# A change to a kernel

A Trainium2 kernel in raw Bass. Each change is traced through the code before it is run; then its result is given, and at the end why.

## The inputs

From the reference program:

~~~python
D_MODEL = 1024
BATCH = 1
SEQ = 1024
DEPTH = 1
D_MIX = D_MODEL
D_POOL = D_MIX // 2
POOL_WINDOWS = (2, 4, 8, 16)
N_POOL_GROUPS = len(POOL_WINDOWS)
POOL_GROUP = D_POOL // N_POOL_GROUPS
HEAD_DIM = 64
D_ATTN = D_MIX - D_POOL
N_HEADS = D_ATTN // HEAD_DIM
N_KV_HEADS = 2
GQA_GROUP = N_HEADS // N_KV_HEADS
D_KV = N_KV_HEADS * HEAD_DIM
WINDOW = 128
BLOCK = 128
IN_WIDTHS = (D_POOL, D_POOL, D_ATTN, D_KV, D_KV, D_ATTN)
D_IN = sum(IN_WIDTHS)
EPS = 1e-6
NEG_INF = -1e30
CHUNK = 64
Q_BLOCK = 128
H_FOX = 8
H_CHK = 8
W_FOX = H_FOX * HEAD_DIM
W_CHK = H_CHK * HEAD_DIM
LEFT_CHUNKS = 8
MAX_REL = 128
N_REL = 2 * MAX_REL + 1
N_BRANCH = 2
D_FF = 4 * D_MODEL
NEG = -1e30
N_IN = 3 * W_FOX + H_FOX + 3 * W_CHK + N_BRANCH * D_MODEL
SPLITS = tuple(np.cumsum([W_FOX, W_FOX, W_FOX, H_FOX, W_CHK, W_CHK, W_CHK]).tolist())
_drawn_inputs = setup_inputs
def setup_inputs(seed=0):
    out = dict(first_inputs(seed))
    for name, value in second_inputs(seed + 1).items():
        if name != "x":
            out[name + "_2"] = value
    return out
def setup_inputs(seed=0):
    import zlib
    import numpy as np
    out = dict(_drawn_inputs(seed))
    spreads = {}
    factors = {'attn_sinks': 5.432,
     'norm1_2': 8.0,
     'rel_bias_2': 3.264,
     'norm2_2': 3.597,
     'final_norm_2': 2.673}
    for name, (base, spread) in spreads.items():
        noise = np.random.default_rng([zlib.crc32(name.encode()), seed]).standard_normal(out[name].shape)
        drawn = base * np.exp(spread * noise) if base else spread * noise
        out[name] = __import__('jax').numpy.asarray(drawn.astype(out[name].dtype))
    for name, factor in factors.items():
        out[name] = (out[name] * factor).astype(out[name].dtype)
    return out
~~~

## The kernel

This version passes the check below. Parts that the changes do not touch are left out, as marked.

~~~python
import concourse.bass as bass
from concourse import mybir
from contextlib import ExitStack
F32 = mybir.dt.float32
F32R = mybir.dt.float32r
ALU = mybir.AluOpType
ACT = mybir.ActivationFunctionType
EPS = 1e-6
# ... lines 9 to 22 stand in the diff
    def __init__(self, plan, engine, name, urgency, unit=1, slack=0):
        self.engine, self.name, self.urgency, self.unit = engine, name, urgency, unit
        self.slack = slack
        self.steps = []
        self.sem = plan.scope.enter_context(plan.nc.semaphore(name))
        plan.streams.append(self)
    def __call__(self, cost, emit, *after):
        flat, todo = [], list(after)
        while todo:
            a = todo.pop(0)
            if isinstance(a, (list, tuple)):
                todo = list(a) + todo
            elif a is not None:
                flat.append(a)
        s = Step(self, self.unit * (len(self.steps) + 1), cost, emit, flat)
        self.steps.append(s)
        return s
class Plan:
# ... lines 41 to 43 left out
    def merge(self):
        steps = [s for st in self.streams for s in st.steps]
        for s in steps:
            s.late = s.urgency
        best = None
        for n in range(ROUNDS):
            queues = self.forward(n > 0)
            end = max(s.done for s in steps if s.stream.unit == 1)
            if best is None or end < best[0]:
# ... lines 53 to 55 left out
    def backward(self, queues, end):
        users = {}
        last = {}
        for e, q in queues.items():
            for i, s in enumerate(q):
                users.setdefault(s, [])
                if i + 1 < len(q) and e == "tensor":
                    users[s].append((q[i + 1], 0))
                elif s.value < s.stream.unit * len(s.stream.steps):
                    users[s].append((s.stream.steps[s.value // s.stream.unit], 0))
                for d in s.after:
                    users.setdefault(d, []).append((s, delay(d.stream.engine, e) + s.stream.slack))
        for s in sorted(users, key=lambda s: -s.begin):
            done = min([u.late - gap for u, gap in users[s]], default=end)
            s.late = done - (s.cost + 2500 if s.stream.unit == 16 else s.cost)
    def forward(self, ranked):
        queues = {e: [] for e in ("tensor", "vector", "scalar", "gpsimd", "sync")}
        free = dict.fromkeys(queues, 0.0)
        by = {e: [s for s in self.streams if s.engine == e] for e in queues}
        at = {s.name: 0 for s in self.streams}
        wire = port = 0.0
        left = sum(len(s.steps) for s in self.streams)
        for s in self.streams:
            for st in s.steps:
                st.begin = st.done = None
        while left:
            best = None
            for e, streams in by.items():
                mine = None
                for s in streams:
                    i = at[s.name]
# ... lines 87 to 93 stand in the diff
                        t = max(t, d.done + delay(d.stream.engine, e) + s.slack)
                    if st.shared:
                        t = max(t, port - 130)
                    rank = st.late if ranked else st.urgency
                    if mine is None or (t, rank) < mine[:2]:
                        mine = (t, rank, s.name, st, s)
                if mine and (best is None or mine[0] < best[0]):
                    best = (mine[0], e, mine[3], mine[4])
            if best is None:
                stuck = [(s.name, at[s.name], [(d.stream.name, d.value) for d in s.steps[at[s.name]].after
                                               if d.done is None])
                         for s in self.streams if at[s.name] < len(s.steps)]
                raise ValueError("no step can begin: %r" % stuck[:12])
            t, e, st, s = best
            st.begin = t
            if st.shared:
                port = t + st.cost
            if s.unit == 16:
                wire = max(wire, t + 1600) + st.cost
                st.done = wire + 900
                free[e] = t + 430
            else:
                st.done = t + st.cost
                free[e] = st.done
            at[s.name] += 1
            queues[e].append(st)
            left -= 1
        return queues
    def emit(self, engine, queue):
        seen = {}
        for st in queue:
            for d in st.after:
                if seen.get(d.stream.name, 0) < d.value:
                    engine.wait_ge(d.stream.sem, d.value)
                    seen[d.stream.name] = d.value
            st.emit(engine).then_inc(st.stream.sem, st.stream.unit)
def delay(source, sink):
    return 260 if sink == "tensor" else 200 if source == "tensor" or source == sink else 140
class Ring:
    def __init__(self, n):
        self.n, self.next, self.users = n, 0, [[] for _ in range(n)]
    def take(self):
        i = self.next % self.n
        self.next += 1
        old, self.users[i] = self.users[i], []
        return i, old
    def free(self, i, *steps):
        self.users[i] = [s for s in steps if s is not None]
# ... lines 142 to 145 left out
def act(n):
    return 95 + 0.83 * n
def dve_shared(n):
    return Shared(75 + 1.04 * n)
# ... lines 150 to 155 left out
def two_block_kernel(nc, xt, w1, wo1, w2, wfa, wba, wbb, wo2, wup, wdn, poolw, vec, alibi, relb,
# ... lines 157 to 159 left out
    oad = nc.dram_tensor("oa_scratch", (4, 128, 1024), F32, kind="Internal").ap()
    obd = nc.dram_tensor("ob_scratch", (4, 128, 1024), F32, kind="Internal").ap()
    gd = nc.dram_tensor("gate_scratch", (16, 128, 1024), F32, kind="Internal").ap()
    cd = nc.dram_tensor("c_scratch", (64, 128), F32, kind="Internal").ap()
    x2d = nc.dram_tensor("x2_scratch", (2, 128, 8, H), F32, kind="Internal").ap()
    fd = nc.dram_tensor("f_scratch", (7, 128, 14, H), F32, kind="Internal").ap()
    fsd = nc.dram_tensor("fs_scratch", (2, 128, 4, H), F32, kind="Internal").ap()
    with ExitStack() as scope:
        P = Plan(nc, scope)
# ... lines 169 to 190 left out
        Hh, Hl = named["Hh"], named["Hl"]
        Wh = sb(scope, "Wh", [128, 2, 1024], F32R)
        Wl = sb(scope, "Wl", [128, 2, 1024], F32R)
        Wr = sb(scope, "Wr", [128, 3, 1024])
# ... lines 195 to 226 left out
        T = named
        xa, C, y, xb, xe = T["xa"], T["C"], T["y"], T["xb"], T["xe"]
        acc, hb = T["acc"], T["hb"]
        def ps(name):
            return scope.enter_context(nc.psum_tensor(name, [128, H], F32))
        S = [ps("S%d" % i) for i in range(2)]
        TB = [ps("T%d" % i) for i in range(2)]
        PV = ps("PV")
        DB = [ps("D%d" % i) for i in range(3)] + S
        s_ring, t_ring, d_ring, pv_ring = Ring(2), Ring(2), Ring(3), Ring(1)
        ident = cst[:, 0:128]
        ones = cst[:, 128:256]
        pe_norm = Stream(P, "tensor", "pe_norm", 0)
# ... lines 240 to 245 left out
        a_sq = Stream(P, "scalar", "act_squares", 1)
# ... lines 247 to 251 left out
        a_w = Stream(P, "scalar", "act_weights", 5)
        v_norm = Stream(P, "vector", "dve_norm", 0)
# ... lines 254 to 261 left out
        v_w = Stream(P, "vector", "dve_weights", 5)
# ... lines 263 to 265 left out
        d_w = [Stream(P, "sync", "dma_w%d" % i, 2, 16) for i in range(3)]
        d_x = [Stream(P, "sync", "dma_x%d" % i, 1, 16) for i in range(8)]
# ... lines 268 to 271 left out
        def dma(stream, dst, src, kb, *after):
            return stream(kb * 1024 / 360.0, lambda e: e.dma_start(dst, src), *after)
        def once(name, dst, src, kb, *after, urgency=1):
            return dma(Stream(P, "sync", name, urgency, 16), dst, src, kb, *after)
        raw_ring, w_ring = Ring(3), Ring(2)
        on_pool = [False]
        def split(src, dst_hi, dst_lo, waits, *loads_after, rows=1):
            r, old = raw_ring.take()
            dst = Wr[:, r, :] if rows == 1 else Wr[:, r, :].rearrange("p (n c) -> p n c", n=rows)
            ld = dma(d_w[r], dst, src, 512, old, *loads_after)
            hi = a_w(act(1024), lambda e: e.copy(dst_hi, Wr[:, r, :]), ld, waits)
            sub = g_w if on_pool[0] else v_w
            lo = sub(pool2(1024) if on_pool[0] else dve_shared(1024), lambda e: e.tensor_tensor(
                dst_lo, Wr[:, r, :], dst_hi.bitcast(F32), ALU.subtract), hi, waits)
            raw_ring.free(r, hi, lo)
            return hi, lo
        def weights(src, rows=1):
            w, old = w_ring.take()
            hi, lo = split(src, Wh[:, w, :], Wl[:, w, :], old, rows=rows)
            return w, hi, lo
        def mm_group(out_ap, terms, waits, cost):
            n = len(terms)
            last = None
            for i in range(0, n, 4):
                part = terms[i:i + 4]
                def emit(e, part=part, i=i):
                    for j, (st, mv, _) in enumerate(part):
                        m = e.matmul(out_ap, st, mv, start=(i + j == 0), stop=(i + j == n - 1))
                    return m
                need = [s for t in part for s in t[2]]
                last = pe(cost * len(part), emit, waits if i == 0 else None, need)
            return last
        def product(wslot, hi, lo, kcount, koff, mh, ml, ready, n=H):
            d, old = d_ring.take()
            wh = lambda k: Wh[:, wslot, (koff + k) * 128:(koff + k + 1) * 128]
            wl = lambda k: Wl[:, wslot, (koff + k) * 128:(koff + k + 1) * 128]
            ks = k_order if kcount == 8 else range(kcount)
            terms = [(wh(k), mh(k), ready(k)[0:1] + [hi]) for k in ks]
            terms += [(wh(k), ml(k), ready(k)) for k in ks]
            terms += [(wl(k), mh(k), [lo]) for k in ks]
            return d, mm_group(DB[d][:, 0:n], terms, old, 227 * n // H)
        k_order = list(range(8))
        h_ready = [[None] * 8 for _ in range(2)]
        h_users = [None, None]
        def proj(job, half):
            w, hi, lo = job
            d, t = product(w, hi, lo, 8, 0, lambda k: Hh[:, half, k, :], lambda k: Hl[:, half, k, :],
                           lambda k: h_ready[half][k])
# ... lines 320 to 322 left out
        def flush():
            while later:
                later.pop(0)[1]()
        kept = {}
        def run_jobs(order, evac, keep=()):
            for src, key, halves in order:
                job = kept.pop(key) if key in kept else weights(src)
                if key in keep:
                    kept[key] = job
                for half in halves:
                    d, t = proj(job, half)
                    w_ring.free(job[0], t)
                    for x in later:
                        x[0] -= 1
                    while later and later[0][0] <= 0:
                        later.pop(0)[1]()
                    f = evac(key, half, d, t)
                    if f:
                        later.append(list(f))
        def split_to(hi_ap, lo_ap, src, n, waits, after, pool_lo):
            hi = a_norm(act(n), lambda e: e.copy(hi_ap, src), after, waits)
            lo = (g_w if pool_lo else v_nlo)(pool2(n) if pool_lo else dve_shared(n), lambda e: e.tensor_tensor(
                lo_ap, src, hi_ap.bitcast(F32), ALU.subtract), hi, after)
            return hi, lo
        c_ld = once("dma_cst", cst[:, :], consts[:, 0:256], 128, urgency=0)
# ... lines 348 to 354 stand in the diff
        vt_free = [warm]
        s_ring.free(0, warm)
        mhalf = g_n(300, lambda e: e.memset(sm[:, 12:16], -0.5))
        ms_t = sb(scope, "ms_t", [128, 8])
        rs_t = sb(scope, "rs_t", [128, 8])
# ... lines 360 to 365 stand in the diff
                s = a_sq(act(n), lambda e: e.activation(part, x, ACT.Square), ready, acc_free[half])
            else:
                i, old = hb_ring.take()
                s = a_sq(act(n), lambda e: e.activation(hb[:, i, cs], x, ACT.Square), ready, old)
                s = (add or v_sq)((pool2 if add else dve_shared)(n), lambda e: e.tensor_tensor(
# ... lines 371 to 387 stand in the diff
                    m = e.transpose(into[:, b * 128:b * 128 + 128],
                                    rs_t[:, half * 4 + b:half * 4 + b + 1].broadcast_to([128, 128]), ident)
                return m
            f = pe_norm((b1 - b0) * 109, lambda e: spread(e, bank), c)
            if extra:
                f = pe_norm((b1 - b0) * 109, lambda e: spread(e, extra[0]), c, extra[1])
            acc_free[half] = [a]
            return f
        def to_h(half, k, src, gcol, rs, waits):
            i, old = hb_ring.take()
            a = v_norm(dve(H) + 50, lambda e: e.scalar_tensor_tensor(
                hb[:, i, :], src[:, half, k, :], vc[:, gcol + k:gcol + k + 1], PV[:, :], ALU.mult, ALU.mult),
                rs, old, norm_in, loaded)
            hi = a_norm(act(H), lambda e: e.copy(Hh[:, half, k, :], hb[:, i, :]), a, waits)
            lo = v_nlo(dve_shared(H), lambda e: e.tensor_tensor(Hl[:, half, k, :], hb[:, i, :],
                                                          Hh[:, half, k, :].bitcast(F32), ALU.subtract), hi, waits)
            hb_ring.free(i, hi, lo)
            h_ready[half][k] = [hi, lo]
            return a, lo
        norm_in = []
        xl = [[None] * 4 for _ in range(2)]
        d_x[0].urgency = 0
        for i in range(3):
            d_w[i].urgency = 2 * i + 1
# ... lines 412 to 419 stand in the diff
        v_x = [Stream(P, "vector", "dve_x%d" % i, 4 * i) for i in range(2)]
        hb_ring = Ring(2)
        for half in range(2):
# ... lines 423 to 432 stand in the diff
            rs = rstd(half)
            rsb_ready[half] = a_norm(act(H), lambda e, half=half: e.copy(rsb[:, half, :], PV[:, :]), rs)
            pv_ring.free(0, rsb_ready[half])
        norm1_end = [lo] + rsb_ready
        v_sq.urgency = 0
        hb_ring = Ring(4)
        def scaled(half, d, t):
            return v_ev(dve(H), lambda e: e.tensor_tensor(DB[d][:, :], DB[d][:, :], rsb[:, half, :], ALU.mult), t,
                        rsb_ready[half])
        def cols(half):
            return slice(half * H, half * H + H)
        def q_evac(QQ, half, d, t, waits):
            cs, bank = cols(half), DB[d]
            h0 = a_ev(act(H), lambda e: e.activation(QQ(0)[0:64, cs], bank[0:64, :], ACT.Copy, scale=0.125), t, waits)
            h1 = a_ev(act(H), lambda e: e.activation(QQ(1)[64:128, cs], bank[64:128, :], ACT.Copy, scale=0.125), t)
            l0 = v_ev(dve(H), lambda e: e.scalar_tensor_tensor(
                QQ(0)[64:128, cs], bank[0:64, :], 0.125, QQ(0)[0:64, cs].bitcast(F32), ALU.mult, ALU.subtract), h1)
            l1 = v_ev(dve(H), lambda e: e.scalar_tensor_tensor(
                QQ(1)[0:64, cs], bank[64:128, :], 0.125, QQ(1)[64:128, cs].bitcast(F32), ALU.mult, ALU.subtract), h1)
            d_ring.free(d, l1)
            return [h1, l1]
        def k_evac(K, kset, half, d, t, waits):
            cs, bank = cols(half), DB[d]
            r = [slice(0, 64), slice(64, 128)]
            for h in range(2):
                hi = a_ev(act(H), lambda e, h=h: e.copy(K[r[h], h, 0, cs], bank[r[h], :]), t, waits)
            ends = [hi]
            for h in range(2):
                lo = v_ev(dve(H), lambda e, h=h: e.tensor_tensor(
                    K[r[h], h, 1, cs], bank[r[h], :], K[r[h], h, 0, cs].bitcast(F32), ALU.subtract), hi)
                ends.append(lo)
                ends.append(dma(d_k[kset][half][h], K[r[1 - h], h, :, cs].bitcast(F32), K[r[h], h, :, cs].bitcast(F32),
# ... lines 465 to 467 left out
        def v_copy(d, t, scale=None):
            if scale is not None:
                a = v_ev(dve(H), lambda e: e.tensor_tensor(vt[:, :], DB[d][:, :], rsb[:, scale, :], ALU.mult), t,
                         rsb_ready[scale], vt_free[0])
            else:
                a = a_ev(act(H), lambda e: e.copy(vt[:, :], DB[d][:, :]), t, vt_free[0])
            d_ring.free(d, a)
            return a
        def v_evac(V, half, ready, waits):
            d, old = d_ring.take()
# ... lines 478 to 481 left out
            t = pe(4 * 109, tr, ready, old)
# ... lines 483 to 485 left out
            hi = a_ev(act(H), lambda e: e.copy(dst[:, :, :, 0:64], src), t, waits)
            lo = v_ev(dve(H), lambda e: e.tensor_tensor(dst[:, :, :, 64:128], src,
                                                        dst[:, :, :, 0:64].bitcast(F32), ALU.subtract), hi, waits)
# ... lines 489 to 491 left out
        al = once("dma_alibi", alb[:, :, :], alibi, 1024, xl[1][3])
# ... lines 493 to 498 left out
        def swa_front(qt, b):
# ... lines 500 to 507 left out
            def qk(e):
                for hh in range(2):
                    o = S[si][:, hh * 256 + lo_col:hh * 256 + 256]
                    q = QQs[:, qt % 3, hh, b * 128:b * 128 + 128]
                    ks = slice(b * 128 + 128 - n, b * 128 + 128)
# ... lines 513 to 536 left out
        def swa_back(row):
# ... lines 538 to 557 left out
            _, pvold = pv_ring.take()
# ... lines 559 to 592 left out
        def ev1(key, half, d, t):
# ... lines 594 to 606 left out
            elif kind == "ag":
                s, st = silu2(d, t)
                ct = C[:, half, 4 + i, :]
                f = v_ev(dve_shared(H), lambda e: e.scalar_tensor_tensor(ct, ct, 0.5, tg[:, s, :], ALU.mult, ALU.mult),
                         st, o_done[i, half])
                tg_ring.free(s, f)
                c_done[half, 4 + i] = f
            elif kind == "u":
# ... lines 615 to 621 left out
                cp = v_ev(dve(H), lambda e: e.tensor_tensor(into, DB[d][:, :], rsb[:, half, :], ALU.mult), t,
# ... lines 623 to 627 left out
                for lv in range(g + 1):
                    dst, sh = bufs[lv % 2], 1 << lv
                    off2 = off + sh
                    last = v_ev(dve_shared(528 - off2), lambda e, dst=dst, src=src, off2=off2, off=off, sh=sh:
# ... lines 632 to 635 left out
                if half == 0:
                    m = v_ev(90, lambda e: e.tensor_tensor(pt[:, 0:16], src[:, 16:32], rcp[:, g, :], ALU.mult), waits, rc_ld)
                    v_ev(90, lambda e: e.tensor_tensor(pt[:, 0:16], pt[:, 0:16], uu[:, 16:32], ALU.subtract), m)
                    f = v_ev(dve_shared(496), lambda e: e.scalar_tensor_tensor(
                        pt[:, 16:H], src[:, 32:528], 1.0 / w, uu[:, 32:528], ALU.mult, ALU.subtract), last)
                else:
                    f = v_ev(dve_shared(H), lambda e: e.scalar_tensor_tensor(
                        pt, src[:, 16:528], 1.0 / w, uu[:, 16:528], ALU.mult, ALU.subtract), waits)
# ... lines 644 to 648 left out
        def pool_mix(g, half, s, st):
                m, old = d_ring.take()
                mx = pe(858, lambda e: e.matmul(DB[m][:, :], pwt[:, g * 128:g * 128 + 128], pb[:, half, :],
                                                start=True, stop=True), pooled[g, half], old, pw)
                pb_free[half] = mx
                f = v_ev(dve(H), lambda e: e.scalar_tensor_tensor(
                    C[:, half, g, :], DB[m][:, :], sm[:, 8 + g:9 + g], tg[:, s, :], ALU.mult, ALU.mult),
                    mx, st, hsc, norm1_end)
                d_ring.free(m, f)
                tg_ring.free(s, f)
                c_done[half, g] = f
        pooled, gated = {}, {}
        attn1_end = []
        J = lambda lst: [(w1[n], key, halves) for n, key, halves in lst]
        both = [0, 1]
        first = ((12, ("k", 0)), (8, ("q", 0)), (13, ("v", 0)), (9, ("q", 1)))
        places = ((QQs[:, 2, 0, :], QQs[:, 2, 1, :]), (T["W4"][:, 0, :], T["W4"][:, 1, :]),
# ... lines 666 to 690 stand in the diff
        on_pool[0] = True
        d_ring.n = 5
        d_ring.users += [list(s_ring.users[i]) for i in range(2)]
        together(0, resident[0], resident[1])
        together(0, resident[2])
# ... lines 696 to 701 stand in the diff
        w_ring.free(0, together(1, resident[2]))
        w_ring.free(1, together(1, resident[3]))
        flush()
        for i in range(2):
            s_ring.users[i] = d_ring.users[3 + i]
        d_ring.n = 3
        d_ring.next = 0
        attention1(0)
        attention1(1)
        run_jobs(J([(10, ("q", 2), both)]), ev1)
        attention1(2)
        run_jobs(J([(11, ("q", 3), both)]), ev1)
        attention1(3)
        run_jobs(J([(14 + i, ("ag", i), both) for i in range(3)]), ev1)
        attn1_end[:] = st1["end", 3] + st1["end", 2]
        pw = once("dma_poolw", pwt[:, :], poolw, 256, attn1_end)
        rc_ld = once("dma_counts", rcp[:, :, :], consts[:, 256:320], 32, attn1_end)
# ... lines 719 to 726 left out
        for half in range(2):
            for c in range(4):
                xb_ld[half, c] = dma(d_x[half * 4 + c], xb[:, half, 2 * c:2 * c + 2, :],
                                     xt[half, :, 2 * c:2 * c + 2, :], 512, attn1_end, xb_ld.get((half, c - 1)))
        k_order[:] = [4, 5, 6, 0, 1, 2, 3, 7]
        for half in range(2):
            old = h_users[half]
            for i, k in enumerate(k_order):
                h_ready[half][k] = list(split_to(Hh[:, half, k, :], Hl[:, half, k, :], C[:, half, k, :], H,
                                                 old, c_done[half, k], i % 3 == 1))
        y_ready = {}
        def ev2(n, half, d, t):
            cp = a_ev(act(H), lambda e: e.copy(y[:, half, n, :], DB[d][:, :]), t, h_ready[half][n], h_ready[half][7], h_ready[half][k_order[4]])
            d_ring.free(d, cp)
            y_ready[half, n] = cp
            squares(half, n, y, [cp] + attn1_end)
        def residual_and_norm(half):
            rs = rstd(half)
            xs = []
            for k in range(8):
                yk, xk = y[:, half, k, :], xb[:, half, k, :]
                a = v_norm(dve(H) + 50, lambda e, k=k, yk=yk: e.scalar_tensor_tensor(
                    yk, yk, vc[:, G_POST + k:G_POST + k + 1], PV[:, :], ALU.mult, ALU.mult), rs, y_ready[half, k])
                b = v_res(dve_shared(H), lambda e, yk=yk, xk=xk: e.tensor_tensor(xk, xk, yk, ALU.add), a, xb_ld[half, k // 2])
                xs.append(b)
            pv_ring.free(0, a)
            sp = dma(d_s[half], x1d[half], xb[:, half, :, :], 2048, xs[-1])
            for k in range(8):
                squares(half, k, xb, xs[k])
            rs = rstd(half)
            for k in range(8):
                a, lo = to_h(half, k, xb, G_N1, rs, h_users[half])
            pv_ring.free(0, a)
            return sp, [b, a, lo, h_ready[half][7][0]], xs[-1]
        for half in range(2):
            on_pool[0] = False
            run_jobs([(wo1[n], n, [half]) for n in range(8)], ev2)
            if half == 0:
                x1_spill0, _, y0_end = residual_and_norm(0)
# ... lines 766 to 773 left out
        def forget_weights():
            r, rold = raw_ring.take()
            w, wold = w_ring.take()
            ld = dma(d_w[r], Wr[:, r, 0:64], wfa, 32, rold)
# ... lines 778 to 784 left out
        def forget_proj(job, half):
            w, Wf, ready = job
# ... lines 787 to 795 left out
        def forget_cumulate():
            _, old = pv_ring.take()
# ... lines 798 to 842 left out
        def head_bias(hd):
            s = hd % 2
            if hd < 8:
                ld = dma(d_nb[s], nb[:, s, :],
# ... lines 847 to 849 left out
            ld = dma(d_nb[s], nb[:, s, 384:640], relb[h], 128, nb_free[s])
# ... lines 851 to 855 left out
        def row_front(hd, qb, bias):
# ... lines 857 to 859 left out
            k0 = 0 if fox else max(0, qb - 4)
# ... lines 861 to 907 left out
        def pair_back(hd, j, rows):
# ... lines 909 to 925 left out
            _, pvold = pv_ring.take()
            n_mm = 2 * len(blocks)
            done = 0
# ... lines 929 to 1014 left out
        def gates(ids, waits=None):
            def ev(i, half, d, t):
                if waits is None:
# ... lines 1018 to 1023 left out
                if waits is None:
# ... lines 1025 to 1045 left out
        def load_o(which, src, waits):
            for i in range(4):
                o_ready[which, i] = split(src[i], oh[:, i, :], ol[:, i, :], waits, list(o_spill[which, i].values()))
# ... lines 1049 to 1065 left out
        def operand(src, kn, *ready):
            i, old = wq.take()
            wh, wl = wslot(Wh, i, kn), wslot(Wl, i, kn)
# ... lines 1069 to 1077 left out
        def weight_sums(jobs, cut, kn, which):
# ... lines 1079 to 1083 left out
            cost = pool2(128 * kn)
# ... lines 1085 to 1100 left out
        def group(classes, evac, spare=None):
# ... lines 1102 to 1112 left out
            for p, bk in early_order if spare else all_order if len(source) == 7 else one_class_order:
                if p not in source:
                    continue
                src, ready = source[p]
# ... lines 1117 to 1120 left out
                bank = spare if bk == 3 else banks[set_n][bk]
                first = bk not in begun
                begun.add(bk)
                wh, wl = wslot(Wh, w, kn), wslot(Wl, w, kn)
# ... lines 1125 to 1128 left out
                for i in range(0, len(terms), 4):
                    part = terms[i:i + 4]
                    def emit(e, part=part, i=i, n=len(terms), bank=bank, first=first):
                        for j, (st, mv, _) in enumerate(part):
                            m = e.matmul(bank[:, :], st, mv, start=first and i + j == 0, stop=i + j == n - 1,
                                         skip_group_check=not first)
                        return m
# ... lines 1136 to 1164 left out
        def load_gate(i, *waits):
            ld = dma(d_gl[i % 4], gate_place(i)(i % 8, slice(0, 1024)), gd[i], 512, gate_end[i, 0], gate_end[i, 1],
# ... lines 1167 to 1174 left out
        place = {"T1": (0, 0), "T3": (1, 0), "T2": (1, 1), "T4": (0, 1)}
# ... lines 1176 to 1178 left out
        for k in range(4):
            ld = dma(d_o4[k], o_raw[:, k, :], oad[k], 512, att_end, list(o_spill[0, k].values()))
# ... lines 1181 to 1184 left out
        for name, k0 in (("B11", 0), ("B21", 2), ("B22", 2)):
            slot_ready[name] = o_split[k0:k0 + 2]
        for name, (half, j) in place.items():
# ... lines 1188 to 1214 left out
        def branch_evac(n0):
# ... lines 1216 to 1225 left out
            def evac(p, bank, t):
# ... lines 1227 to 1242 left out
                i, dst, key = (2, u3, "u3") if p == 5 else (1, u2, "u2")
# ... lines 1244 to 1299 left out
        for half in both:
# ... lines 1301 to 1304 left out
        for half in range(2):
# ... lines 1306 to 1336 left out
        for half in range(2):
# ... lines 1338 to 1357 left out
        for name, half, k0 in (("B11", 0, 0), ("B21", 0, 4), ("B12", 1, 0), ("B22", 1, 4)):
# ... lines 1359 to 1470 left out
        def fill(src, kn, after):
# ... lines 1472 to 1477 left out
            ready = []
# ... lines 1479 to 1510 left out
        def reload(half, c, after):
            ld = dma(d_x[half * 4 + c], xe[:, half, 2 * c:2 * c + 2, :], x2d[half, :, 2 * c:2 * c + 2, :], 512,
# ... lines 1513 to 1517 left out
        for st in d_w4:
# ... lines 1519 to 1533 left out
        def down_evac(n0, par, have):
# ... lines 1535 to 1544 left out
            def evac(p, bank, t):
                b = bank[:, :]
                if p == 1:
                    s["p1"] = a_ev(act(H), lambda e: e.copy(p1t, b), t, p1_old[par])
                    p1_old[par] = [add_p1(1, n0 + 1), add_p1(0, n0 + 1)]
                    if 6 not in have:
                        p1_old[par].append(add_p1(1, n0))
                    return s["p1"]
                if p == 6:
                    f = [add(1, n0, b, t)]
                    if 1 in have:
                        p1_old[par].append(add_p1(1, n0))
# ... lines 1557 to 1576 left out
        def next_chunk(which, at):
            c, kn, p0 = chunks[at]
            sent = [s for g in range(p0, p0 + kn) for s in f_spill[g]]
            for i, p in enumerate(classes[which]):
                late = std_done[min(5 + i, 7)] if at == 0 and which == 1 else None
                name = fill(fd[p - 1, :, p0:p0 + kn, :], kn, [sent, late])
                if p in now[which]:
                    unused.append(now[which][p])
                now[which][p] = name
        for step in range(18):
            at = {}
            for which in (5, 1):
                n, j = divmod(step - lag[which], 4)
                if 0 <= n < 4:
                    at[which] = n
                    if j == 0:
                        next_chunk(which, n)
            if 5 not in at and std[1] is None:
                unused += [now[5][p] for p in classes[5]]
                std[1] = fill(fsd[1], 4, [fs_spill[1, f] for f in range(4)])
            j = step % 4
            parts = []
            for n in sorted(set(at.values()), reverse=True):
                c, kn, _ = chunks[n]
                jobs = [raw_job(wdn[c, 2 * j + i, :, 1024 - 256 * kn:1024], 256 * kn) for i in range(2)]
                ps = [p for which in at if at[which] == n for p in classes[which]]
                parts.append((jobs, down_cut(kn), kn, ps, {p: now[which][p] for which in at if at[which] == n
                                                           for p in classes[which]}))
            group(parts, down_evac(2 * j, step % 2, [p for part in parts for p in part[3]]))
        to_whole_jobs()
        for half in range(2):
            acc_free[half] = acc_free[half] + raw4.users[3]
        hb_ring = Ring(4)
        for i in range(4):
            hb_ring.users[i] = [s for u in sx_users for s in u]
        d_ring = Ring(5)
        for i in range(5):
            d_ring.users[i] = bank_old[i // 3][i % 3]
        d_ring.next = 3 if group_n[0] % 2 == 1 else 0
        for n in range(8):
# ... lines 1617 to 1623 stand in the diff
        def last_finals(cuts, one, other):
            def scale(k, cs, bank, *after):
                xk = xe[:, 1, k, cs]
                return v_fin(dve(cs.stop - cs.start), lambda e: e.scalar_tensor_tensor(
                    xk, xk, vc[:, G_FIN + k:G_FIN + k + 1], bank[:, cs], ALU.mult, ALU.mult), after)
            acc_free[1] = sums_done[cuts[0].start]
            rs0 = rstd(1, cuts[0], *one)
# ... lines 1631 to 1637 stand in the diff
                    store(1, k - 1, k + 1, cuts[0], a)
            cs = cuts[1]
            n = cs.stop - cs.start
            spread = acc[:, 1, 0:n]
            cp = a_q(act(n), lambda e: e.copy(spread, PV[:, cs]), rs1, sums_done[0], rs0)
            done = [g_q(pool2(n), lambda e, xk=xe[:, 1, k, cs]: e.tensor_tensor(xk, xk, spread, ALU.mult), cp, x_add[1, k])
                    for k in range(2)]
            for k in range(2, 8):
                a = scale(k, cs, other[0], rs1)
# ... lines 1647 to 1654 stand in the diff
            for k in range(8):
                xk = xe[:, half, k, :]
                a = v_fin(dve(H), lambda e, xk=xk, k=k: e.scalar_tensor_tensor(
                    xk, xk, vc[:, G_FIN + k:G_FIN + k + 1], PV[:, :], ALU.mult, ALU.mult), rs)
                if k % 2 == 1:
                    store(half, k - 1, k + 1, every, a)
# ... lines 1661 to 1666 stand in the diff
        quarters = (slice(0, H // 2), slice(H // 2, H))
        spare = unused.pop(0)
        sh, sl = (x.rearrange("p (j k) h -> p j (k h)", j=2) for x in slots[spare])
        places = [(Wh[:, i, :], Wl[:, i, :]) for i in (w_ring.next % 2, 1 - w_ring.next % 2)]
        places += [(sh[:, j, :], sl[:, j, :]) for j in range(2)]
        olds = [w_ring.users[w_ring.next % 2], w_ring.users[1 - w_ring.next % 2], slot_last[spare], slot_last[spare]]
        g_q = Stream(P, "gpsimd", "pool_squares", 1)
        a_q = Stream(P, "scalar", "act_final", 3)
        last_jobs = [split(wdn[0, 2 * n2:2 * n2 + 2, :, 0:512].rearrange("n p c -> p n c"), *places[n2], olds[n2], rows=2)
                     for n2 in range(4)]
        fh, fl = slots[std[1]]
        for cs in quarters:
            for n in range(8):
                d, old = d_ring.take()
                hi, lo = last_jobs[n // 2]
                wh, wl = (x[:, n % 2 * H:n % 2 * H + H].rearrange("p (k f) -> p k f", k=4) for x in places[n // 2])
                terms = [(wh[:, k, :], fh[:, k, cs], slot_ready[std[1]][k][0:1] + [hi]) for k in range(4)]
                terms += [(wh[:, k, :], fl[:, k, cs], slot_ready[std[1]][k]) for k in range(4)]
                terms += [(wl[:, k, :], fh[:, k, cs], [lo]) for k in range(4)]
                t = mm_group(DB[d][:, 0:H // 2], terms, old, 119)
                xk = xe[:, 1, n, cs]
                f = v_ev(dve(H // 2), lambda e, d=d, xk=xk: e.tensor_tensor(xk, DB[d][:, 0:H // 2], xk, ALU.add),
# ... lines 1689 to 1695 stand in the diff
            sums_done[cs.start] = acc_free[1]
        last_finals(quarters, (TB[1], t_ring.users[1]), (TB[0], bank_old[1][2]))
        queues = P.merge()
        written = stores + [x1_spill0, x1_spill1, cstate["spill"]] + [s.steps[-1] for s in d_o + d_g + d_sp]
        with nc.Block() as block:
            @block.tensor
            def _(e):
                P.emit(e, queues["tensor"])
            @block.vector
            def _(e):
                P.emit(e, queues["vector"])
            @block.scalar
            def _(e):
                P.emit(e, queues["scalar"])
            @block.gpsimd
            def _(e):
                P.emit(e, queues["gpsimd"])
            @block.sync
            def _(e):
                P.emit(e, queues["sync"])
                for s in written:
                    e.wait_ge(s.stream.sem, s.value)
# ... lines 1718 to 1729 left out
def layouts(i):
    import numpy as np
    def jobs(w, k=8):
# ... lines 1733 to 1750 left out
    consts = np.concatenate([np.eye(128), np.ones((128, 128)), rows(counts), t[:, None] <= t[None, :]], axis=1)
    a = dict(
        xt=i["x"][0].T.reshape(8, 128, 2, H).transpose(2, 1, 0, 3),
        w1=jobs(i["w_in"][0]),
        wo1=jobs(i["w_out"][0]),
        w2=jobs(np.concatenate([w2[:, :1536], w2[:, 1544:]], axis=1)),
# ... lines 1757 to 1759 left out
        wo2=jobs(i["w_out_2"][0]),
        wup=jobs(i["w_up_2"][0]),
        wdn=np.stack([jobs(w) for w in i["w_down_2"][0].reshape(4, 1024, 1024)]),
# ... lines 1763 to 1772 left out
~~~

## The check

Each version is built for the chip and then run in the instruction-level simulator with its race detector on. The run must end, and the outputs must be finite and agree with the reference within bounds. A version can fail by a data race, a semaphore race, a deadlock, NaN or inf, wrong values, a read of memory that it has not written, or a refusal by the build. The simulator fills memory that was never written with NaN and refuses most reads of bytes that still belong to an earlier tile. The race detector takes semaphore waits and drains, with what follows from them, as order. Queue order serves between TensorE's matmuls and transposes, except in the row-tile case below; on another engine it does not order a compute instruction's write after an earlier compute instruction's read, whatever the distance. It also counts as data races, when nothing orders them, two engines on one PSUM bank and 32-partition quadrant, reads included; two matmuls from different row tiles of one tiling mode into one bank and quadrant; and two Pool instructions in which different Q7 cores both read or both write the same 16 partitions, the cores being counted from each operand's start partition. A wait on an engine's compute instruction covers its earlier compute instructions. Most reads of SBUF or PSUM bytes last written under another tensor's name are refused, padding included.

## Change 1, to the kernel above

~~~diff
--- before.py
+++ after.py
@@ -9,14 +9,14 @@
 NEG = -1e30
 BIG = 3.0e38
 H = 512
-ROUNDS = 4
+ROUNDS = 6
 class Shared(float):
     pass
 class Step:
-    __slots__ = ("shared", "stream", "value", "cost", "emit", "after", "begin", "done", "urgency", "late")
+    __slots__ = ("behind", "shared", "stream", "value", "cost", "emit", "after", "begin", "done", "urgency", "late")
     def __init__(self, stream, value, cost, emit, after):
         self.stream, self.value, self.cost, self.emit, self.after = stream, value, cost, emit, after
-        self.begin = self.done = None
+        self.begin = self.done = self.behind = None
         self.shared = isinstance(cost, Shared)
         self.urgency = stream.urgency
 class Stream:
@@ -87,7 +87,7 @@
                     if i >= len(s.steps):
                         continue
                     st = s.steps[i]
-                    if any(d.done is None for d in st.after):
+                    if any(d.done is None for d in st.after) or st.behind and st.behind.begin is None:
                         continue
                     t = free[e]
                     for d in st.after:
@@ -348,7 +348,7 @@
         loaded = once("dma_vec", vc[:, :], vec, 34, urgency=-1)
         nsink = v_norm(dve(8), lambda e: e.tensor_scalar(sm[:, 0:8], vc[:, SINK:SINK + 8], -1.0, None, ALU.mult), loaded)
         hsc = v_norm(dve(4), lambda e: e.tensor_scalar(sm[:, 8:12], vc[:, PSC:PSC + 4], 0.5, None, ALU.mult), loaded)
-        n_warm = 20
+        n_warm = 12
         z = g_n(500, lambda e: e.memset(vt[:, :], 0.0))
         for i in range(n_warm):
             warm = pe_warm(430 if i < 12 else 215, lambda e: e.matmul(S[0][:, 0:128], vt[:, 0:128], vt[:, 0:128], start=True, stop=True), z)
@@ -360,6 +360,11 @@
         acc_free = [[], []]
         hb_ring = Ring(3)
         every = slice(0, H)
+        def square_alone(half, k, src, ready, cs):
+            i, old = hb_ring.take()
+            s = a_sq(act(cs.stop - cs.start), lambda e: e.activation(hb[:, i, cs], src[:, half, k, cs], ACT.Square), ready, old)
+            hb_ring.free(i, s)
+            return hb[:, i, cs], s
         def squares(half, k, src, ready, cs=every, add=None):
             part, x, n = acc[:, half, cs], src[:, half, k, cs], cs.stop - cs.start
             if k == 0:
@@ -371,17 +376,22 @@
                     part, part, hb[:, i, cs], ALU.add), s, acc_free[half])
                 hb_ring.free(i, s)
             acc_free[half] = [s]
-        def rstd(half, cs=every, bank=PV, old=None, extra=None):
+        def rstd(half, cs=every, bank=PV, old=None, extra=None, alone=None):
             old = pv_ring.take()[1] if old is None else old
             b0, b1 = cs.start // 128, cs.stop // 128
             ms, rs = ms_t[:, half * 4 + b0:half * 4 + b1], rs_t[:, half * 4 + b0:half * 4 + b1]
-            def sums(e):
+            def sums(e, src=acc[:, half, cs], at=0):
                 for b in range(b0, b1):
-                    m = e.matmul(bank[:, b:b + 1], acc[:, half, b * 128:(b + 1) * 128], ones[:, 0:1],
+                    m = e.matmul(bank[:, at + b:at + b + 1], src[:, (b - b0) * 128:(b - b0 + 1) * 128], ones[:, 0:1],
                                  start=True, stop=True)
                 return m
             a = pe_norm((b1 - b0) * 112 + 350, sums, acc_free[half], old, c_ld)
             b = v_norm(100, lambda e: e.tensor_scalar(ms, bank[:, b0:b1], 1.0 / 1024, EPS, ALU.mult, ALU.add), a)
+            if alone:
+                x, squared = alone
+                a = pe_norm((b1 - b0) * 112 + 350, lambda e: sums(e, x, 4), squared)
+                b = v_norm(100, lambda e: e.scalar_tensor_tensor(ms, bank[:, 4 + b0:4 + b1], 1.0 / 1024, ms, ALU.mult, ALU.add),
+                           a, b)
             c = g_n(1050, lambda e: e.tensor_tensor(rs, ms, sm[:, 12:12 + b1 - b0], ALU.pow), b, mhalf)
             def spread(e, into):
                 for b in range(b0, b1):
@@ -412,8 +422,11 @@
         for half in range(2):
             for c in range(4):
                 d_x[half * 4 + c].urgency = 4 * half + (2 if c else 0)
-                xl[half][c] = dma(d_x[half * 4 + c], xa[:, half, 2 * c:2 * c + 2, :],
-                                  xt[half, :, 2 * c:2 * c + 2, :], 512)
+                if half + c:
+                    ld = dma(d_x[half * 4 + c], xa[:, half, 2 * c:2 * c + 2, :], xt[half, :, 2 * c:2 * c + 2, :], 512)
+                    xl[half][c] = [ld, ld]
+                else:
+                    xl[0][0] = [once("dma_first%d" % k, xa[:, 0, k, :], xt[0, :, k, :], 256, urgency=k) for k in range(2)]
                 d_x[half * 4 + c].urgency = 1
         rsb, rsb_ready = T["rsb"], [None, None]
         a_x = [Stream(P, "scalar", "act_x%d" % i, 4 * i) for i in range(2)]
@@ -423,10 +436,10 @@
             v_sq.urgency = 4 * half
             for c in range(4):
                 for k in (2 * c, 2 * c + 1):
-                    squares(half, k, xa, xl[half][c])
+                    squares(half, k, xa, xl[half][c][k % 2])
                     g = vc[:, G_PRE + k:G_PRE + k + 1]
                     hi = a_x[half](act(H) + 130, lambda e, k=k, g=g, half=half: e.activation(
-                        Hh[:, half, k, :], xa[:, half, k, :], ACT.Copy, scale=g), xl[half][c], loaded)
+                        Hh[:, half, k, :], xa[:, half, k, :], ACT.Copy, scale=g), xl[half][c][k % 2], loaded)
                     lo = v_x[half](dve_shared(H), lambda e, k=k, g=g, half=half: e.scalar_tensor_tensor(
                         Hl[:, half, k, :], xa[:, half, k, :], g, Hh[:, half, k, :].bitcast(F32), ALU.mult, ALU.subtract), hi)
                     h_ready[half][k] = [hi, lo]
@@ -666,25 +679,46 @@
                   (Wh[:, 0, :], Wl[:, 0, :]), (Wh[:, 1, :], Wl[:, 1, :]))
         def together(half, *jobs):
             banks_ = [d_ring.take() for _ in jobs]
-            for k in range(0, 8, 2):
+            for ks in ((0,), (1,), (2, 3), (4, 5), (6, 7)):
                 for (wh, wl, hi, lo, key), (d, old) in zip(jobs, banks_):
                     for n, (W, X, wr) in enumerate(((wh, Hh, hi), (wh, Hl, hi), (wl, Hh, lo))):
-                        def emit(e, k=k, n=n, W=W, X=X, d=d):
-                            for j in (k, k + 1):
+                        def emit(e, ks=ks, n=n, W=W, X=X, d=d):
+                            for j in ks:
                                 m = e.matmul(DB[d][:, :], W[:, j * 128:j * 128 + 128], X[:, half, j, :],
                                              start=(j + n == 0), stop=(j == 7 and n == 2))
                             return m
-                        t = pe(454, emit, [h_ready[half][j][n == 1] for j in (k, k + 1)], wr, old)
+                        t = pe(227 * len(ks), emit, [h_ready[half][j][n == 1] for j in ks], wr[ks[0] > 1], old)
             h_users[half] = t
             for (wh, wl, hi, lo, key), (d, old) in zip(jobs, banks_):
                 f = ev1(key, half, d, t)
                 if f:
                     later.append(list(f))
             return t
+        slices = []
+        def sliced(jobs, parts):
+            took = [raw_ring.take() for _ in jobs]
+            his, los = [[] for _ in jobs], [[] for _ in jobs]
+            for a, b in parts:
+                for i, (src, wh, wl) in enumerate(jobs):
+                    r, old = took[i]
+                    raw = Wr[:, r, a:b]
+                    if a == 0:
+                        ld = once("dma_slice%d" % i, raw, src[:, a:b], (b - a) / 2, old)
+                        slices.append(ld)
+                    else:
+                        ld = dma(d_w[r], raw, src[:, a:b], (b - a) / 2, old)
+                    his[i].append(a_w(act(b - a), lambda e, a=a, b=b, raw=raw, wh=wh: e.copy(wh[:, a:b], raw), ld))
+                    los[i].append(v_w(dve_shared(b - a), lambda e, a=a, b=b, raw=raw, wh=wh, wl=wl: e.tensor_tensor(
+                        wl[:, a:b], raw, wh[:, a:b].bitcast(F32), ALU.subtract), his[i][-1]))
+            for i, (r, old) in enumerate(took):
+                raw_ring.free(r, his[i][-1], los[i][-1])
+            return list(zip(his, los))
         a_w.urgency = v_w.urgency = 1
         resident = []
+        opened = sliced([(w1[n], *place) for (n, key), place in zip(first[:2], places)], ((0, 256), (256, 1024)))
         for (n, key), (wh, wl) in zip(first, places):
-            resident.append((wh, wl, *split(w1[n], wh, wl, None), key))
+            hi, lo = opened.pop(0) if opened else ([step, step] for step in split(w1[n], wh, wl, None))
+            resident.append((wh, wl, hi, lo, key))
         a_w.urgency = v_w.urgency = 5
         for i in range(3):
             d_w[i].urgency = 2
@@ -696,6 +730,10 @@
         together(0, resident[3])
         flush()
         together(1, resident[0])
+        opening = [xl[0][0][0], loaded, slices[0], xl[0][0][1], slices[1], xl[0][1][0],
+                   d_w[0].steps[0], d_w[1].steps[0], xl[0][2][0], xl[0][3][0], c_ld, d_w[2].steps[0]]
+        for first_one, second in zip(opening, opening[1:]):
+            second.behind = first_one
         st1["freed"] = together(1, resident[1])
         for i in range(4):
             spr.users[i] = [st1["freed"]]
@@ -1617,7 +1655,10 @@
             squares(0, n, xe, x_add[0, n])
             sums_done[0] = acc_free[0]
         stores = []
-        def store(half, k0, k1, cs, *after):
+        def store(half, k0, k1, cs, *after, by=None):
+            if by:
+                stores.append(dma(by, out[half, :, k0:k1, cs], xe[:, half, k0:k1, cs], (cs.stop - cs.start) * (k1 - k0) / 2, after))
+                return
             s = d_out[len(stores) % len(d_out)]
             stores.append(dma(s, out[half, :, k0:k1, cs], xe[:, half, k0:k1, cs], (cs.stop - cs.start) * (k1 - k0) / 2,
                               after, stores[-len(d_out):][:1] if len(stores) >= len(d_out) else None))
@@ -1631,7 +1672,7 @@
             first_three = [scale(k, cuts[0], one[0], rs0) for k in range(3)]
             store(1, 0, 2, cuts[0], first_three[1])
             acc_free[1] = sums_done[cuts[1].start]
-            rs1 = rstd(1, cuts[1], *other, extra=(PV, pv_ring.take()[1]))
+            rs1 = rstd(1, cuts[1], *other, extra=(PV, pv_ring.take()[1]), alone=alone)
             for k in range(3, 8):
                 a = scale(k, cuts[0], one[0], v_norm.steps[-1])
                 if k % 2 == 1:
@@ -1647,8 +1688,8 @@
                 if k in (3, 5):
                     store(1, k - 1, k + 1, cs, a)
                 elif k > 5:
-                    store(1, k, k + 1, cs, a)
-            store(1, 0, 2, cs, done)
+                    store(1, k, k + 1, cs, a, by=d_act[1] if k == 6 else None)
+            store(1, 0, 2, cs, done, by=d_act[0])
         def final(half):
             acc_free[half] = sums_done[0]
             rs = rstd(half)
@@ -1661,6 +1702,7 @@
             return a
         v_fin = Stream(P, "vector", "dve_final", 1)
         d_out = [Stream(P, "sync", "dma_out%d" % i, 0, 16) for i in range(12)]
+        d_act = [Stream(P, "scalar", "dma_last%d" % i, 9, 16) for i in range(2)]
         v_fin.urgency = 4
         pv_ring.free(0, final(0))
         v_fin.urgency = 1
@@ -1689,7 +1731,10 @@
                          t, x_add[1, n])
                 d_ring.free(d, f)
                 x_add[1, n] = f
-                squares(1, n, xe, f, cs, g_q if cs.start == 0 else None)
+                if cs.start and n == 7:
+                    alone = square_alone(1, n, xe, f, cs)
+                else:
+                    squares(1, n, xe, f, cs, g_q if cs.start == 0 else None)
                 if cs.start and n < 2:
                     x_add[1, n] = a_q(act(H // 2) + 60, lambda e, n=n, xk=xk: e.activation(
                         xk, xk, ACT.Copy, scale=vc[:, G_FIN + n:G_FIN + n + 1]), f, a_sq.steps[-1])
~~~

### Trace

1. Hunks, in order.
 - ROUNDS goes from 4 to 6. `Step` gains `behind`. `forward` skips a head step whose `behind` has not begun.
 - `n_warm` goes from 20 to 12.
 - New `square_alone` writes an `hb` slot.
 - `rstd` gains `alone`: a second set of ones-matmuls into columns 4+b of the same bank, and a second vector op on `ms`.
 - The first x load becomes two DMAs. `xl` entries become lists, indexed by `k % 2`.
 - `together` walks (0), (1), (2,3), (4,5), (6,7), and `wr` is a pair.
 - `sliced` loads two weight jobs in two column parts.
 - `opening` chains `behind`.
 - `store` gains `by`; the `d_act` streams sit on the scalar queue.
 - The last square, n=7 of the second quarter, goes to `square_alone`.

2. `behind`: can `merge` get stuck at "no step can begin"? The chain is dma_first0, loaded, slices[0], dma_first1, slices[1], x chunk 1, d_w[0].steps[0], d_w[1].steps[0], x chunk 2, x chunk 3, c_ld, d_w[2].steps[0]. `raw_ring` starts with three empty slots: `sliced` takes 0 and 1, and the third job's `split` takes 2. All these loads therefore have empty `after`, and each is the first step of its own stream. Every predecessor can begin, so the chain drains. `begin is None` also treats a begin of 0.0 correctly. No cycle arises.

3. `sliced`: are the bytes written before they are read? Job 0, part (0,256): DMA into `Wr[:, 0, 0:256]`, copy to `wh[:, 0:256]` after `ld`, then the subtract after `his[i][-1]`. Part (256,1024) uses `d_w[0]` and other columns. `raw_ring.free(r, his[i][-1], los[i][-1])` names only the last pair. A wait on the last scalar and vector steps covers the earlier ones on those engines, so the reload of raw slot 0 is ordered. The two halves carry separate semaphores, so their counts do not mix.

4. `together`: for ks=(0,), `wr[0]` covers columns 0:128. For (1,) it covers 128:256. For (2,3), `ks[0] > 1` selects `wr[1]`, covering 256:1024. Jobs 2 and 3 pass `[step, step]`. `start` is true only at j=0, n=0, and `stop` only at j=7, n=2, which is the last matmul of that bank. `h_ready[half][j][n == 1]` is unchanged in meaning. The accumulation is sound.

5. x loads: `xl[0][0]` holds two steps on separate streams, each for one k. Chunk entries `[ld, ld]` index correctly. `dma_alibi` receives a list, which `Stream.__call__` flattens. This closes on that flattening loop.

6. `d_act`: DMAs on the ScalarE queue use the hardware descriptor path, which the Trainium skill allows for SP and ACT. The k=6 store waits on `a`; the 0:2 store waits on `done`. Both land in `stores`, so they are in `written`, and sync waits for them at the end. In `store`, the slot `len(stores) % 12` and the wait on the store twelve back still refer to the same position, and a skipped stream is harmless. Six more semaphores appear; the total cannot be formed from the printed lines.

7. `square_alone` at n=7, cs=256:512: an `hb` slot is taken with `old`, and Square waits on `f` and `old`. The slot is released on the square rather than on its PE reader, but this is the last n of the last quarter, and no later printed step takes a slot. `sums(e, x, 4)` indexes `src[:, (b-b0)*128...]`, so b=2 and 3 read columns 0:128 and 128:256 of the 256-wide slice. The operand shape is right.

8. `rstd(1, cuts[1], *other, ..., alone=alone)`: `bank` is `TB[0]`, b0=2, b1=4. Values first. The first sums write columns 2 and 3. `b` reads `bank[:, 2:4]` into `ms`, as total/1024 + EPS. The second sums write columns 6 and 7. Their `start=True` clears has_written bits, not data. The second vector op waits on `a, b` and adds columns 6:8, scaled, to `ms`. It takes one PSUM tensor input and one SBUF one, which is legal. Values come out right.

9. Does anything order the second sums after the first vector read? The lines:
 `b = v_norm(100, lambda e: e.tensor_scalar(ms, bank[:, b0:b1], ...), a)`
 `a = pe_norm(..., lambda e: sums(e, x, 4), squared)`
 The second matmuls wait only on `squared`, the ScalarE square of n=7. The first `b` is a VectorE read of `TB[0]`, all 128 partitions. The columns differ, but the bank and quadrants are the same. The Trainium skill says collisions go by bank × quadrant, disjoint columns included, and that engines need a semaphore between them.

10. Could `squared` carry the order indirectly? It waits on `f` for n=7, a vector step, and that wait covers vector steps queued earlier. So `b` would be covered if it were queued before `f` of n=7. Estimate from the end of group 6, t=0. Group 7 takes 12 × 119 = 1428, so f7 begins near 1628. The path to `b` is f6 (about 200 plus 340), Square (140 plus 307), the vector add (140 plus 341), then 260 to PE: about 1728. That falls after group 7, so the sums end near 2302 and `b` begins near 2500. `b` is thus queued after f7, and `squared` does not cover it. `dve(n)` is left out, so f6's cost is approximate, but the margin is several hundred ns.

11. Could another PE wait lie between the two sums? Both are consecutive in `pe_norm`, and group 7 was the last matmul group. `spread` follows only after `c`. The `old` users of `TB[0]` predate this. No PE wait on `b` is printed. PE queue order orders the two matmul sets against each other, not against VectorE. The cost model places `b` just before the second sums, but model time is no semaphore.

12. Tail after that: `c` waits on the second `b`, so `spread` into `TB[0]` and `PV` is ordered. The scale of k=7 in place follows through `c`, the second `b`, the second sums and `squared`, so the square's read of `xe` is safe.

13. Weighing: the start-up reordering, weight slices, split loads and scalar-queue stores all close. The open access is the second set of ones-matmuls writing `TB[0]` while the first `tensor_scalar` may still read that bank, with no wait between. Values would otherwise be right, so the race detector is expected to report a PSUM bank conflict first. The remaining doubt is a schedule that queues `b` before f7.

Verdict before the run: it fails with a data race (chance of passing: 14 in 100).

### Result

The version failed with a data race.

~~~text
PsumBankConflict: PSUM bank conflict (core 0): PE WRITE(T0) and the earlier DVE READ(T0) both use PSUM bank 2, partitions 0-31, and nothing orders them: the earlier instruction is DVE instruction #2466 and engine PE is only synchronized with DVE instructions through #2465.
Prior Instruction I-16201 : DVE TensorScalarPtr wait:S[pe_norm]>=24 out=[dt.float32@ms_t_set+6:[[8, 128], [1, 2]]] in=[dt.float32@T0_set+2:[[512, 128], [1, 2]], 0.0009765625, 0.000001] op0=AluOpType.mult reverse0=False op1=AluOpType.add reverse1=False apply_transpose=False is_tensor_scalar_addr=False is_scalar_tensor_tensor=False is_tensor_tensor_scan=False negate_second_output=False  update:S[dve_norm]++1
Current Instruction I-11060 :  PE Matmult wait:S[act_squares]>=93 out=[dt.float32@T0_set+6:[[512, 128], [1, 1]]] in=[dt.float32@cst_set+128:[[256, 128], [1, 1]], dt.float32@hb_set+256:[[2048, 128], [1, 128]]] start_tensor_calc=True stop_tensor_calc=True tile_size=(128, 128) tile_position=(0, 0) 
~~~

## Trying a fix

Step 9 found this fault: the PE Matmult on `T0_set+6` waits only for `S[act_squares]>=93`, which orders DVE through #2465, while the TensorScalarPtr reading `T0_set+2` is #2466. The second `sums` must wait on the first `b`.

~~~diff
--- before.py
+++ after.py
@@ -390,5 +390,5 @@
             if alone:
                 x, squared = alone
-                a = pe_norm((b1 - b0) * 112 + 350, lambda e: sums(e, x, 4), squared)
+                a = pe_norm((b1 - b0) * 112 + 350, lambda e: sums(e, x, 4), squared, b)
                 b = v_norm(100, lambda e: e.scalar_tensor_tensor(ms, bank[:, 4 + b0:4 + b1], 1.0 / 1024, ms, ALU.mult, ALU.add),
                            a, b)
~~~

The second `sums` now waits on the `dve_norm` count of the first `tensor_scalar`, so its read of `TB[0]` ends before columns 6 and 7 are written. That step depends only on the first sums, so no cycle arises, and no semaphore or space is added. The reads after it already wait through `a`, `b` and `c`. The remaining risk is a later fault in the tail stores or an order that the re-ranked queues expose; the fault stood near the end, so this weighs little. Chance of passing: 92 in 100.

The patched version passed the check.

The pass confirms that the one added wait removes the reported conflict and that no later fault shows in the simulator; the patched version was not run on a chip. It cures the fault with a real semaphore order between the first `tensor_scalar` and the second `sums`. It gives up only the overlap of those two, which the bank rule forbids; the rest of the change stays. The printed code shows no other place to mend.

## Why change 1 failed

The deciding rule, in the check's text and in the Trainium skill's PSUM page, is that two engines on one bank and quadrant need order even at disjoint columns. Before the change `rstd` had one set of sums, and the next PE write, `spread`, waited on `c`, which waits on `b`. On a chip an overlap can return wrong data and raise `PSUM_COLLISION`, by that page; whether the two overlap in time there was not run.

The trace in hindsight. The forecast was right. Steps 9 to 11 decided it and hold: same bank, the wait only on `squared`, no other wait between. Step 10's times rest partly on a guess, since `dve` is left out; the message settles the doubt it left, because `b` lay just past what PE had covered. The pass of the patched version supports, in the simulator, the closings of steps 2 to 8 and 12, including the semaphore total that step 6 could not form. No second fault showed.

To carry over. When a second matmul set is added to a PSUM bank after another engine's read of a first set there, check that a wait, direct or through other steps, orders the new matmuls after that read, since disjoint columns of one bank and quadrant give no safety.
